# A change to a kernel

A Trainium2 kernel in Tile. Each change is traced through the code before it is run; then its result is given, and at the end why.

## The inputs

From the reference program:

~~~python
D_MODEL = 2048
BATCH = 1
SEQ = 512
DEPTH = 2
N_MIXERS = 2
N_FOX = (DEPTH + 1) // 2
N_RWKV = DEPTH // 2
FOX_HEAD_DIM = 64
FOX_HEADS = D_MODEL // FOX_HEAD_DIM
Q_BLOCK = 128
RWKV_HEAD_DIM = 64
RWKV_HEADS = D_MODEL // RWKV_HEAD_DIM
DECAY_LORA = max(32, int(round(1.8 * math.sqrt(D_MODEL) / 32)) * 32)
ICLR_LORA = max(32, int(round(1.8 * math.sqrt(D_MODEL) / 32)) * 32)
VRES_LORA = max(32, int(round(1.3 * math.sqrt(D_MODEL) / 32)) * 32)
N_SHIFT_MIX = 6
NORM_EPS = 1e-6
LNX_EPS = 64e-5
kernel_name = "fox_rwkv7_interleaved_adaln_trunk"
_drawn_inputs = setup_inputs
def setup_inputs(seed: int = 0) -> dict:
    key = jax.random.key(seed)
    ks = iter(jax.random.split(key, 40))
    D, H = D_MODEL, FOX_HEADS
    def nrm(shape, scale):
        return jax.random.normal(next(ks), shape, jnp.float32) * scale
    def uni(shape, lo, hi):
        return jax.random.uniform(next(ks), shape, jnp.float32, minval=lo, maxval=hi)
    return {
        "x": nrm((BATCH, SEQ, D), 1.0),
        "c": nrm((BATCH, D), 1.0),
        "norm_w": 1.0 + nrm((DEPTH, D), 0.02),
        "w_mod": nrm((DEPTH, D, 3 * D), D ** -0.5),
        "b_mod": nrm((DEPTH, 3 * D), 0.02),
        "fox_w_in": nrm((N_FOX, D, 4 * D + H), D ** -0.5),
        "fox_b_f": uni((N_FOX, H), 1.0, 4.0),
        "fox_q_norm_w": 1.0 + nrm((N_FOX, FOX_HEAD_DIM), 0.02),
        "fox_k_norm_w": 1.0 + nrm((N_FOX, FOX_HEAD_DIM), 0.02),
        "fox_w_out": nrm((N_FOX, D, D), D ** -0.5),
        "rwkv_mu": uni((N_RWKV, N_SHIFT_MIX, D), 0.0, 1.0),
        "rwkv_w_in": nrm((N_RWKV, 4, D, D), D ** -0.5),
        "rwkv_w0": uni((N_RWKV, D), -6.0, -1.0),
        "rwkv_w1": nrm((N_RWKV, D, DECAY_LORA), D ** -0.5),
        "rwkv_w2": nrm((N_RWKV, DECAY_LORA, D), 0.5 * DECAY_LORA ** -0.5),
        "rwkv_a0": nrm((N_RWKV, D), 0.1),
        "rwkv_a1": nrm((N_RWKV, D, ICLR_LORA), D ** -0.5),
        "rwkv_a2": nrm((N_RWKV, ICLR_LORA, D), 0.5 * ICLR_LORA ** -0.5),
        "rwkv_v0": nrm((N_RWKV, D), 0.1),
        "rwkv_v1": nrm((N_RWKV, D, VRES_LORA), D ** -0.5),
        "rwkv_v2": nrm((N_RWKV, VRES_LORA, D), 0.5 * VRES_LORA ** -0.5),
        "rwkv_k_k": 0.85 + nrm((N_RWKV, D), 0.02),
        "rwkv_k_a": 1.0 + nrm((N_RWKV, D), 0.02),
        "rwkv_r_k": nrm((N_RWKV, RWKV_HEADS, RWKV_HEAD_DIM), 0.1),
        "rwkv_lnx_w": 1.0 + nrm((N_RWKV, D), 0.02),
        "rwkv_lnx_b": nrm((N_RWKV, D), 0.02),
        "rwkv_w_out": nrm((N_RWKV, D, D), D ** -0.5),
    }
def setup_inputs(seed=0):
    import zlib
    import numpy as np
    out = dict(_drawn_inputs(seed))
    spreads = {}
    factors = {'norm_w': 3.114,
     'fox_q_norm_w': 8.0,
     'fox_k_norm_w': 8.0,
     'rwkv_a0': 3.169,
     'rwkv_v0': 2.924,
     'rwkv_lnx_w': 40.631,
     'rwkv_lnx_b': 39.123,
     'rwkv_k_k': 4.902,
     'rwkv_k_a': 2.676}
    for name, (base, spread) in spreads.items():
        noise = np.random.default_rng([zlib.crc32(name.encode()), seed]).standard_normal(out[name].shape)
        drawn = base * np.exp(spread * noise) if base else spread * noise
        out[name] = __import__('jax').numpy.asarray(drawn.astype(out[name].dtype))
    for name, factor in factors.items():
        out[name] = (out[name] * factor).astype(out[name].dtype)
    return out
~~~

## The kernel

This version passes the check below. Parts that the changes do not touch are left out, as marked.

~~~python
from contextlib import ExitStack, contextmanager
from heapq import heappop, heappush
import numpy as np
import concourse.bass as bass
import concourse.tile as tile
from concourse import mybir
from concourse.masks import make_identity
F = mybir.dt.float32
R = mybir.dt.float32r
AF = mybir.ActivationFunctionType
OP = mybir.AluOpType
AX = mybir.AxisListType
PSUM = bass.MemoryType.PSUM
DRAM = bass.MemoryType.DRAM
P = 128
T = 512
D = 2048
KT = D // P
WK = 4
H = 32
DH = 64
C = 64
NCH = T // C
LW, LA_, LV = 96, 96, 64
NS0 = 32 + 5 * P
NS1 = 6 * P
NL = LW + LA_ + LV
EDEC = float(np.exp(-0.5))
LN2 = float(np.log(2.0))
V_NW, V_BM, V_MU = 0, 2, 8
V_W0, V_A0, V_V0, V_KK, V_KA, V_RK, V_LW, V_LB = 14, 15, 16, 17, 18, 19, 20, 21
NV = 22
def wtiles(w):
    n = w.shape[1] // P
    return np.ascontiguousarray(w.reshape(KT, P, n, P).transpose(2, 1, 0, 3))
def lay(x, c, norm_w, w_mod, b_mod, fox_w_in, fox_b_f, fox_q_norm_w, fox_k_norm_w,
# ... lines 37 to 61 left out
    o["qkw"] = ac(np.stack([np.tile(fox_q_norm_w[0], 2), np.tile(fox_k_norm_w[0], 2)], 1))
# ... lines 63 to 65 left out
    def __init__(self, tc, engine):
        self.tc, self.engine, self.on, self.last, self.clock = tc, engine, False, None, None
    def __getattr__(self, name):
        f = getattr(self.engine, name)
        def issue(*a, **k):
            with ExitStack() as s:
                if self.on and self.last is not None:
                    s.enter_context(self.tc.issue_after(self.last.ins))
                self.last = f(*a, **k)
            if self.clock and name in ("matmul", "transpose"):
                o, n = a[0], 1
                for d in o.shape[1:]:
                    n *= d
                self.clock.t += (1 if a[2].dtype == R else 4) * n * o.shape[0] / P / 2400
            return self.last
        return issue
    @contextmanager
    def behind(self):
        on, self.on = self.on, True
        yield
        self.on = on
class Flow:
    def __init__(self):
        self.t, self.n, self.heap = 0, 0, []
    def start(self, at, task):
        self.n += 1
        heappush(self.heap, (at, self.n, task))
    def run(self):
        while self.heap and self.heap[0][0] <= self.t:
            at, _, task = heappop(self.heap)
            d = next(task, None)
            if d is not None:
                self.start(max(at, self.t - 0.8) + d, task)
    def drain(self):
        while self.heap:
            self.t = max(self.t, self.heap[0][0])
            self.run()
def body(ctx, tc, a, out, dbg=None, stop=0):
    nc = tc.nc
    pe, act, dve, pool, sp = (InOrder(tc, e) for e in (nc.tensor, nc.scalar, nc.vector,
                                                       nc.gpsimd, nc.sync))
    dbg = dbg or {}
    cp = ctx.enter_context(tc.tile_pool(name="cp", bufs=1))
    wp = ctx.enter_context(tc.tile_pool(name="wp", bufs=4))
# ... lines 110 to 112 left out
    def act_pool(name, bufs):
        ast.close()
        cur["a"] = ast.enter_context(tc.tile_pool(name=name, bufs=bufs, side="right",
                                                   reuse_waits="tile"))
    pst = ExitStack()
    ctx.callback(pst.close)
    def psum(name, **tags):
        pst.close()
        cur["p"] = pst.enter_context(tc.tile_pool(name=name, bufs=1, space=PSUM,
                                                  reuse_waits="tile"))
        cur["t"] = tags
        assert sum(tags.values()) <= 8
    dr = ctx.enter_context(tc.tile_pool(name="dr", bufs=1, space=DRAM))
    def bank(tag, bufs=None):
        return cur["p"].tile([P, T], F, tag=tag, bufs=cur["t"][tag], name=tag)
    vecs = cp.tile([P, NV, KT], F, name="vecs")
    sp.dma_start(vecs, a["vecs"])
    qkw = cp.tile([P, 2], F, name="qkw")
    sp.dma_start(qkw, a["qkw"])
    bf = cp.tile([32, 1], F, name="bf")
    sp.dma_start(bf, a["bf"])
    ident = cp.tile([P, P], F, name="ident")
    make_identity(nc, ident)
    blk = cp.tile([P, P], F, name="blk")
# ... lines 137 to 139 left out
    onesD = cp.tile([P, P], F, name="onesD")
    pool.memset(onesD, 1.0 / D)
    eps = cp.tile([P, 1], F, name="eps")
    pool.memset(eps, 1e-6)
    one = cp.tile([P, 1], F, name="one")
    pool.memset(one, 1.0)
    qwn = cp.tile([P, 1], F, name="qwn")
    pool.tensor_scalar(qwn, qkw[:, 0:1], DH ** -0.5, None, op0=OP.mult)
    bsc = cp.tile([P, 2, KT], F, name="bsc")
    for l in range(2):
        pool.tensor_scalar(bsc[:, l, :], vecs[:, V_BM + 3 * l + 1, :], 1.0, None, op0=OP.add)
    mraw = cp.tile([P, 6, 2 * KT], F, name="mraw")
    shift = cp.tile([P, 2, KT], F, name="shift")
    scale = cp.tile([P, 2, KT], F, name="scale")
    gate = cp.tile([P, 2, KT], F, name="gate")
    lneps = cp.tile([P, 1], F, name="lneps")
    pool.memset(lneps, 64e-5)
    nfloor = cp.tile([P, 1], F, name="nfloor")
    pool.memset(nfloor, -2.0 ** 26 * 1e-24 / DH)
    floor = cp.tile([P, 1], F, name="floor")
    pool.memset(floor, 2.0 ** 26 * 1e-24 / DH)
    oka = cp.tile([P, KT], F, name="oka")
    pool.tensor_scalar(oka, vecs[:, V_KA, :], -1.0, 1.0, op0=OP.mult, op1=OP.add)
    lnb = cp.tile([P, 1], F, name="lnb")
    pool.memset(lnb, 10.0 * LN2)
    center = cp.tile([P, P], F, name="center")
    pool.tensor_tensor(out=center, in0=ident, in1=blk, op=OP.subtract)
    blkr = cp.tile([P, P], R, name="blkr")
    act.activation(blkr, blk, AF.Copy)
    centerr = cp.tile([P, P], R, name="centerr")
    act.activation(centerr, center, AF.Copy)
    vfT = dr.tile([KT, P, T], F, name="vfT")
    x1d = dr.tile([KT, P, T], F, name="x1d")
    qrow = dr.tile([4, H, T], F, name="qrow")
    krow = dr.tile([4, H, T], F, name="krow")
    h1d = dr.tile([KT, P, T + 1], F, name="h1d")
    atd = dr.tile([KT, P, NCH, C], F, name="atd")
    bkd = dr.tile([KT, P, 2, NCH, C], F, name="bkd")
    qtd = dr.tile([KT, P, NCH, C], F, name="qtd")
    mld = dr.tile([4, P, 32, 32], F, name="mld")
    qld = dr.tile([4, P, 32, 32], F, name="qld")
    kTd = dr.tile([KT, P, T], F, name="kTd")
    ipd = dr.tile([KT, P, T], F, name="ipd")
    aad = dr.tile([KT, P, T], F, name="aad")
    svd = dr.tile([KT, P, T], F, name="svd")
    rTd = dr.tile([KT, P, T], F, name="rTd")
    vvd = dr.tile([KT, P, T], F, name="vvd")
    vtd = dr.tile([KT, T, P], F, name="vtd")
    ypd = dr.tile([KT, P, T], F, name="ypd")
    gd = dr.tile([KT, P, T], F, name="gd")
    mxd = dr.tile([3, KT, P, T], F, name="mxd")
    ogd = dr.tile([KT, P, T], F, name="ogd")
    zrd = dr.tile([KT, P, T], F, name="zrd")
    def act_hi(hi, src):
        act.activation(hi, src, AF.Copy)
    def split(hi, lo, src):
        act_hi(hi, src)
        dve.tensor_tensor(out=lo, in0=src, in1=hi, op=OP.subtract)
    def new_act(k):
        hi = cur["a"].tile([P, T], R, tag="hi", name="hi")
        lo = cur["a"].tile([P, T], R, tag="lo", name="lo")
        return hi, lo
    def wload(src, nk, m, tag="", pool_=None, bufs=None):
        q = pool_ or wp
        raw = q.tile([P, nk, m], F, tag="raw" + tag, name="raw", bufs=bufs or (3 if q is wp else None))
        sp.dma_start(raw, src)
        hi = q.tile([P, nk, m], R, tag="whi" + tag, name="whi", bufs=bufs)
        lo = q.tile([P, nk, m], R, tag="wlo" + tag, name="wlo", bufs=bufs)
        split(hi, lo, raw)
        return hi, lo
    def mm3(o, w, k, x, first, last, m0=0, m1=P):
        wh, wl = w
        xh, xl = x
        pe.matmul(o, wh[:, k, m0:m1], xh, start=first, stop=False)
        pe.matmul(o, wl[:, k, m0:m1], xh, start=False, stop=False)
        pe.matmul(o, wh[:, k, m0:m1], xl, start=False, stop=last)
    def proj(src, A):
        o = bank("pj")
        for h in range(0, KT, WK):
            w = wload(src[:, h:h + WK, :], WK, P)
            for k in range(WK):
                mm3(o, w, k, A[h + k], h + k == 0, h + k == KT - 1)
        return o
    mdone = set()
    def mod_unit(mp, cb, l, part, t):
        for h in range(2):
            s = slice(h * D // 2, (h + 1) * D // 2)
            w = mp.tile([P, D // 2], F, tag="wm", name="wm", bufs=3)
# ... lines 228 to 241 left out
    def silu_c(mp):
        cb = mp.tile([P, D], F, name="cb", bufs=1)
        sp.dma_start(cb, a["c"].broadcast_to([P, D]))
        i = act.activation(cb, cb, AF.Silu)
        return cb, i
    def table(name, after):
        with tc.issue_after(after.ins):
            i = act.preload_act_table_set(name)
        return tc.issue_after(i.ins)
    def rstd_of(q, src, e, ev, tag, refine=True, bufs=None):
        r = q.tile([P, T], F, tag=tag, name=tag, bufs=bufs)
        act.activation(r, src, AF.Ln, bias=e)
        act.activation(r, r, AF.Exp, scale=-0.5)
        if refine:
            u = q.tile([P, T], F, tag=tag + "u", name=tag + "u", bufs=1)
            dve.scalar_tensor_tensor(out=u, in0=src, scalar=ev, in1=r, op0=OP.add, op1=OP.mult)
            dve.scalar_tensor_tensor(out=u, in0=u, scalar=-0.5, in1=r, op0=OP.mult, op1=OP.mult)
            dve.scalar_tensor_tensor(out=r, in0=u, scalar=1.5, in1=r, op0=OP.add, op1=OP.mult)
        return r
    def load(q, src, tag, shape=(P, T), bufs=None):
        t = q.tile(list(shape), F, tag=tag, name=tag, bufs=bufs)
        sp.dma_start(t, src)
        return t
    freed, pos = set(), [0]
    def backbone(fl, tiles, at, ready, ends, lead=6):
        units = [(i, k) for i, t in enumerate(tiles) for k in range(t[4] if len(t) > 4 else 0, KT)]
        parts = [tiles[i][0][:, k:k + WK, :] for i, k in units[::WK]]
        ws = {}
        def fetch(i):
            raw = wp.tile([P, WK, P], F, tag="raw", name="raw", bufs=3)
            sp.dma_start(raw, parts[i])
            yield 3.5
            while ws and max(ws) < i - 1:
                yield 0.2
            hi = wp.tile([P, WK, P], R, tag="whi", name="whi")
            lo = wp.tile([P, WK, P], R, tag="wlo", name="wlo")
            act_hi(hi, raw)
            yield 1
            dve.tensor_tensor(out=lo, in0=raw, in1=hi, op=OP.subtract)
            ws[i] = hi, lo
        def ending(task, i):
            yield from task
            freed.add(i)
        for i in range(3):
            for _ in fetch(i):
                pass
        for i in range(3, len(parts)):
            at.setdefault(WK * (i - 3), []).append(fetch(i))
        for u, (i, k) in enumerate(units):
            src, acts, done, j = tiles[i][:4]
            first = u == 0 or units[u - 1][0] != i
            while first and i > 1 and i - 2 not in freed:
                fl.t += 0.2
                fl.run()
            if first:
                o = bank("pj")
                at.setdefault(u + max(0, KT - k - lead), []).append(ending(done(j, o, i), i))
            pos[0] = u
            for t in at.pop(u, ()):
                fl.start(fl.t, t)
            fl.run()
            while (id(acts), k) not in ready or u // WK not in ws:
                fl.t += 0.2
                fl.run()
            mm3(o, ws[u // WK], k % WK, acts[k], first, k == KT - 1)
            if k == KT - 1:
                ends.add(i)
    NZ = 9
    A = []
    act_pool("ap0", 16)
    psum("ps0", pj=2, ss=1, S=2, tr=2, pv=1)
    with ExitStack() as s0:
        lq = s0.enter_context(tc.tile_pool(name="lq", bufs=2, reuse_waits="tile"))
# ... lines 315 to 317 left out
        zq = zst.enter_context(tc.tile_pool(name="zs", bufs=1, side="right", reuse_waits="tile"))
        cbp = cst.enter_context(tc.tile_pool(name="cb", bufs=1, side="right", reuse_waits="tile"))
        zs = [zq.tile([P, T], F, name=f"zs{i}") for i in range(NZ)]
        with tc.tile_pool(name="st0", bufs=2, reuse_waits="tile") as q:
            xs = []
            for k in range(KT):
                x = q.tile([P, T], F, tag=f"r{k}", name=f"x{k}", bufs=1)
                sp.dma_start(x, a["xT"][k])
                xs.append(x)
            acc = q.tile([P, T], F, name="acc", bufs=1)
            act.activation(acc, xs[0], AF.Square)
            for k in range(1, KT):
                sq = q.tile([P, T], F, tag="sq", name="sq")
# ... lines 331 to 339 left out
            for k in range(KT):
# ... lines 341 to 344 left out
                xn = q.tile([P, T], F, tag="xn", name="xn")
# ... lines 346 to 355 left out
                for j in range(NZ):
# ... lines 357 to 362 left out
                    else:
                        z = q.tile([P, T], F, tag="zt", name="zt")
                        act.activation(z, o, AF.Copy)
                        pool.tensor_tensor(out=zs[j], in0=zs[j], in1=z, op=OP.add)
        fl = Flow()
        freed.clear()
        ends, cut, lock, sdone, odone, gdone, ready = (set() for _ in range(7))
# ... lines 370 to 372 left out
        q = sq0.enter_context(tc.tile_pool(name="at", bufs=2, reuse_waits="tile"))
        cmask = q.tile([P, T], F, name="cmask", bufs=1)
# ... lines 375 to 377 left out
        def until(i):
            while i is not None and i not in ends:
                yield 0.2
        def norm(j, i, o, e):
# ... lines 382 to 385 left out
            sq = q.tile([P, T], F, tag="sq", name="sq", bufs=1)
            act.activation(sq, o, AF.Square)
            yield 0.6
            h = q.tile([P, T], R, tag="sqh", name="h", bufs=1)
            l = q.tile([P, T], R, tag="sql", name="l", bufs=1)
# ... lines 391 to 398 left out
            r = q.tile([P, T], F, tag="rs", name="rs", bufs=1)
# ... lines 400 to 402 left out
            u = q.tile([P, T], F, tag="rsu", name="rsu", bufs=1)
# ... lines 404 to 407 left out
            t = q.tile([P, T], F, tag="t", name="t")
# ... lines 409 to 414 left out
        HS = (slice(0, 64), slice(64, 128))
        OFF = [0, 1, 3, 6]
        def gates(fp):
            u, e, lf = (q.tile([P, T], F, tag="Sm", name=n, bufs=3)[0:32] for n in "uel")
# ... lines 419 to 426 left out
            on, cum = (q.tile([P, T], F, tag=f"pT{i}0", name="on", bufs=1)[0:32]
# ... lines 428 to 432 left out
            for i, (sg, row, r0) in enumerate(((1.0, qrow, 2), (-1.0, krow, 0))):
                hr = q.tile([P, T], R, tag=f"k1{i}", name="cr", bufs=1)[0:32]
                pr = q.tile([P, 10 * P], F, tag="pr", name="cs")
# ... lines 436 to 445 left out
        def score(qk, pr, i):
# ... lines 447 to 449 left out
            S = bank("S")
# ... lines 451 to 453 left out
            Sm = q.tile([P, T], F, tag="Sm", name="Sm", bufs=3)
            mx = q.tile([P, 3], F, tag="mx", name="mx", bufs=6)
# ... lines 456 to 463 left out
            rc = q.tile([P, 1], F, tag="rc", name="rc", bufs=4)
            dve.reciprocal(rc, mx[:, 2:3])
            pool.tensor_scalar(pi, pi, rc, 1.0, op0=OP.mult, op1=OP.mult)
        def pair(j):
# ... lines 468 to 470 left out
            qs, ks = (q.tile([68, 2, T], R, tag=n + "2", name=n + "2", bufs=1) for n in "qk")
# ... lines 472 to 474 left out
            for h in range(2):
                s, t = HS[h], HS[1 - h]
                q1, k1 = (q.tile([P, T], R, tag=f"{n}1{h}", name=n + "1", bufs=1)
# ... lines 478 to 493 left out
            for h in range(2):
                prs.append(q.tile([P, 10 * P], F, tag="pr", name="pr"))
# ... lines 496 to 503 left out
            for h in range(2):
                ts = []
                for b in range(4):
# ... lines 507 to 512 left out
                    t = q.tile([P, m], F, tag=f"pT{h}{b}", name="pT", bufs=1)
# ... lines 514 to 528 left out
            t = lq.tile([P, T], F, tag="og", name="og")
# ... lines 530 to 533 left out
        def values(j, o, e):
            yield from until(e)
            vT = q.tile([P, T], F, tag="vT", name="vT", bufs=1)
# ... lines 537 to 543 left out
            v = q.tile([P, 4, P], F, tag="vt", name="vt")
# ... lines 545 to 547 left out
        def first():
            t = lq.tile([P, T], F, tag="z", name="k0")
            act.activation(t, st[2], AF.Copy)
            fl.start(fl.t, norm(0, 0, st[1], None))
            fl.start(fl.t + 0.4, gates(st[0]))
            yield 4
            fl.start(fl.t, norm(0, 1, t, None))
            fl.start(fl.t, values(0, st[3], None))
            yield 4
            fl.start(fl.t, norm(1, 0, st[4], None))
            yield 3
            fl.start(fl.t, norm(1, 1, st[5], None))
        def zfin(j, o, e):
            yield from until(e)
            z = q.tile([P, T], F, tag="zt", name="zt", bufs=2)
            act.activation(z, o, AF.Copy)
            yield 0.6
            pool.tensor_tensor(out=zs[j], in0=zs[j], in1=z, op=OP.add)
            yield 1.5
            sp.dma_start(zrd[j], zs[j])
        def mods(us):
            for u in us:
                fl.start(fl.t, mod_unit(q, cb, *u))
                yield MOD
        def zed(j, o, e):
            z = lq.tile([P, T], F, tag="z", name="z")
# ... lines 574 to 605 left out
        def gatings():
# ... lines 607 to 612 left out
            xp.append(s0.enter_context(tc.tile_pool(name="x1", bufs=1)))
            gz.append(gst.enter_context(tc.tile_pool(name="gz", bufs=1, reuse_waits="tile")))
            for j in range(KT - 2):
                while j not in zdone:
                    yield 0.2
                fl.start(fl.t, gate0(j))
                yield G0
        def halve(k, g):
            G.append(new_act(k))
            act_hi(G[k][0], g)
            yield 0.6
            dve.tensor_tensor(out=G[k][1], in0=g, in1=G[k][0], op=OP.subtract)
            ready.add((id(G), k))
        def gated_act(k):
            while k not in gdone:
                yield 0.2
            yield from halve(k, gs[k])
        def output(j, o, e):
            xr = load(lq, a["xT"][j], "z")
            yield from until(e)
            x = xp[0].tile([P, T], F, name=f"x1{j}")
            dve.scalar_tensor_tensor(out=x, in0=o, scalar=gate[:, 0, j:j + 1], in1=xr,
                                     op0=OP.mult, op1=OP.add)
            sp.dma_start(x1d[j], x)
            x1.append(x)
            if j == 0:
                act.preload_act_table_set("natural_log_exp_and_others")
                acc.append(xp[0].tile([P, T], F, name="acc"))
                act.activation(acc[0], x, AF.Square)
            else:
                sq = lq.tile([P, T], F, tag="og", name="sq")
                act.activation(sq, x, AF.Square)
                if j == KT - 1:
                    acc.append(sq)
                    return
                pool.tensor_tensor(out=acc[0], in0=acc[0], in1=sq, op=OP.add)
        SCORE, MOD, G0 = 2.0, 8.5, 2
        G, x1, acc, xp, gz = [], [], [], [], []
        free = {"g0": 4}
        gs = {}
# ... lines 653 to 659 left out
        fl.start(0, mods([(0, 2, t) for t in range(KT)] + [(1, 1, t) for t in range(KT)] +
                         [(1, 0, t) for t in range(KT)] + [(1, 2, t) for t in range(KT)]))
        fl.start(0, gatings())
        tiles = [(a["wz"][j], A, zfin, j, KT - WK) for j in range(NZ)]
        tiles.append((a["wv"][1], A, values, 1))
        for j in range(2, KT):
            for i, w in enumerate(("wq", "wk")):
                tiles.append((a[w][j], A, lambda j, o, e, i=i: norm(j, i, o, e), j))
            tiles.append((a["wv"][j], A, values, j))
        tiles += [(a["wz"][j], A, zed, j) for j in range(NZ, KT)]
        at = {}
        nu = KT * len(tiles) - NZ * (KT - WK)
        for k in range(KT - 2):
            at.setdefault(nu - 16 + k, []).append(gated_act(k))
        ready |= {(id(A), k) for k in range(KT)}
        tiles += [(a["wo0"][j], G, output, j) for j in range(KT)]
        backbone(fl, tiles, at, ready, ends)
        fl.drain()
        gst.close()
        for e in (pe, dve, act):
            e.on = False
        ss = bank("ss")
        for i, t in enumerate(acc):
            pe.matmul(ss, onesD, t, start=i == 0, stop=i == 1)
        r1 = xp[0]
# ... lines 685 to 689 left out
        A = []
        ks = [bank(t) for t in ("pj", "pj", "x", "x", "S", "S")]
        with tc.tile_pool(name="st1", bufs=2, reuse_waits="tile") as q:
            for k in range(KT):
                xn = q.tile([P, T], F, tag="xn", name="xn")
                dve.scalar_tensor_tensor(out=xn, in0=x1[k], scalar=scale[:, 1, k:k + 1],
                                         in1=rstd1, op0=OP.mult, op1=OP.mult)
                hp = q.tile([P, T + 1], F, tag="hp", name="hp")
# ... lines 698 to 702 left out
                d = q.tile([P, T], F, tag="d", name="d")
                dve.tensor_tensor(out=d, in0=hp[:, 0:T], in1=hp[:, 1:], op=OP.subtract)
                m = q.tile([P, T], F, tag="m", name="m")
# ... lines 706 to 708 left out
                for i, n in ((1, 0), (2, 5)):
                    m = q.tile([P, T], F, tag=f"m{n}", name="m")
                    act.activation(m, d, AF.Copy, scale=vecs[:, V_MU + n, k:k + 1])
                    pool.tensor_tensor(out=m, in0=m, in1=hp[:, 1:], op=OP.add)
                    sp.dma_start(mxd[i, k], m)
                for i, o in enumerate(ks):
                    mm3(o, w, 0, A[k], k == 0, k == KT - 1, i * P, (i + 1) * P)
    def col(v, j):
        return vecs[:, v, j:j + 1]
    def c3(t):
        return t.rearrange("p (c t) -> p c t", c=NCH)
    fl = Flow()
    NK = KT - len(ks)
    UR = NK * KT
    UV = UR + KT * KT
    UZ = UV + KT * KT
    UO = UZ + KT * KT
    mq = ctx.enter_context(tc.tile_pool(name="mq", bufs=2, reuse_waits="tile"))
    pools = ExitStack()
    ctx.callback(pools.close)
    q = pools.enter_context(tc.tile_pool(name="kq", bufs=2, reuse_waits="tile"))
    rms = []
    tables = ExitStack()
    ctx.callback(tables.close)
    tab = set()
    ends, ups, vd, qd, rd, yd, zd = (set() for _ in range(7))
    def until(i):
        while i not in ends:
            yield 0.2
    NHP = 5
    free = {"m": NHP, "eN": 1, "bk": 1, "B": 1, "gab": 12, "qt": 5, "half": 4, "prk": 2, "sv": 1}
    rings = {"S": {}, "x": {}}
    def need(tag):
        r = rings[tag]
        while len(r) > 1 and r[len(r) - 2] > fl.t:
            yield 0.2
        r[len(r)] = 1e9
        return len(r) - 1
    def read(tag, n):
        rings[tag][n] = fl.t + 0.7
    def means(q, w, x, th, tl):
        hi = q.tile([P, T], R, tag=th, name="mhi")
        lo = q.tile([P, T], R, tag=tl, name="mlo")
        act_hi(hi, x)
        yield 0.6
        dve.tensor_tensor(out=lo, in0=x, in1=hi, op=OP.subtract)
        yield 1.8
        n = yield from need("S")
        ss = bank("S")
        pe.matmul(ss, w, hi, start=True, stop=False)
        pe.matmul(ss, w, lo, start=False, stop=True)
        return ss, n
    def take(tag):
        while not free[tag]:
            yield 0.2
        free[tag] -= 1
    def mixed(i, to, k):
        yield from take("m")
        while (i, k) not in premixed:
            yield 0.2
        m = load(mq, mxd[i, k], "hp", bufs=NHP)
        yield 2
        while len(to) < k or pos[0] < (UV, UR, UZ)[i] - 16 + k:
            yield 0.2
        to.append(new_act(k))
        act_hi(to[k][0], m)
        yield 0.5
        dve.tensor_tensor(out=to[k][1], in0=m, in1=to[k][0], op=OP.subtract)
        ready.add((id(to), k))
        free["m"] += 1
    premixed = {(i, k) for i in (1, 2) for k in range(KT)}
    def keep(j, o):
        t = mq.tile([P, T], F, tag="z", name="kt")
        act.activation(t, o, AF.Copy)
        yield 1.5
        sp.dma_start(kTd[j], t)
    lspan = ((0, LW), (LW, LW + LA_), (LW + LA_, NL))
    lb, la = [], []
    def lora_k(q, k):
        if k == 0:
            lb.extend(bank(t) for t in "SSy")
        hp = load(mq, h1d[k], "hp", (P, T + 1), bufs=NHP)
        raw = load(q, a["lora"][k], "rawl", (P, NL))
        yield 4
        wh = q.tile([P, 1, NL], R, tag="whl", name="whl")
        wl = q.tile([P, 1, NL], R, tag="wll", name="wll")
        act_hi(wh[:, 0], raw)
        ns = (1, 4, 3)
        ms = [q.tile([P, T], F, tag=f"m{n}", name="m", bufs=1 + (n == 3)) for n in ns]
        d = q.tile([P, T], F, tag="d", name="d")
        pool.tensor_tensor(out=d, in0=hp[:, 0:T], in1=hp[:, 1:], op=OP.subtract)
        ts = [tuple(q.tile([P, T], R, tag=f"m{x}{n}", name="m" + x) for x in "hl") for n in ns]
# ... lines 801 to 823 left out
    def lora_act(q):
        for o, (m0, m1), fn, nm in zip(lb, lspan, (AF.Tanh, AF.Copy, AF.Copy), "wav"):
            t = q.tile([m1 - m0, T], F, tag="t", name="t", bufs=1)
            act.activation(t, o[0:m1 - m0], fn)
            h = q.tile([m1 - m0, T], R, tag=nm + "h", name=nm + "h", bufs=1)
            l = q.tile([m1 - m0, T], R, tag=nm + "l", name=nm + "l", bufs=1)
            split(h, l, t)
            la.append((h, l))
    uw = {}
    def lora_w(q, g, n):
        nm, rows = (("w2", LW), ("a2", LA_), ("v2", LV))[n]
        raw = load(q, a[nm][:, g * T:(g + 1) * T], "w2r", (rows, T), bufs=3)
        wh = q.tile([rows, T], R, tag="w2h", name="w2h", bufs=6)
        wl = q.tile([rows, T], R, tag="w2l", name="w2l", bufs=6)
        yield 5
        act_hi(wh, raw)
        yield 1.2
        dve.tensor_tensor(out=wl, in0=raw, in1=wh, op=OP.subtract)
        yield 1.2
        uw[g, n] = wh, wl
    def lora_up(q, j, n):
        while (j // 4, n) not in uw:
            yield 0.2
        v = (V_W0, V_A0, V_V0)[n]
# ... lines 848 to 853 left out
        t = q.tile([P, T], F, tag="sig", name="sig", bufs=3)
        yield 0.7
        i = act.activation(t, o, AF.Sigmoid, bias=col(v, j))
        if n == 0:
            yield 0.8
            ip = q.tile([P, T], F, tag="ip", name="ip")
# ... lines 860 to 867 left out
    def values(j, o, e):
# ... lines 869 to 872 left out
        sv = load(vq, svd[j], "sv", bufs=1)
# ... lines 874 to 887 left out
        vt = vq.tile([P, 4, P], F, tag="vt", name="vt", bufs=1)
# ... lines 889 to 895 left out
    def keys(q, j):
# ... lines 897 to 900 left out
        sq = q.tile([P, T], F, tag="sq", name="sq")
        act.activation(sq, kt, AF.Square, scale=col(V_KK, j))
        eI = eIs[0]
# ... lines 904 to 908 left out
        t = q.tile([P, T], F, tag="t", name="t")
# ... lines 910 to 913 left out
        eN = q.tile([P, NCH, C], F, tag="eN", name="eN")
        act.activation(eN, c3(ip), AF.Exp, scale=EDEC)
        yield 2
        kk = q.tile([P, NCH, C], F, tag="kk", name="kk")
        dve.scalar_tensor_tensor(out=kk, in0=c3(kt), scalar=col(V_KK, j), in1=c3(t),
                                 op0=OP.mult, op1=OP.mult)
        at = q.tile([P, NCH, C], F, tag="at", name="at", bufs=2)
# ... lines 921 to 925 left out
        bk = q.tile([P, 2, NCH, C], F, tag="bk", name="bk")
# ... lines 927 to 934 left out
        dve.tensor_tensor(out=bk[:, 1], in0=kk, in1=eN, op=OP.mult)
        free["eN"] += 1
        yield 1
        sp.dma_start(atd[j], at)
        sp.dma_start(bkd[j], bk)
        yield from take("gab")
        gab = q.tile([P, 2, 4, C], F, tag="gab", name="gab", bufs=12)
        for h in range(2):
            s = slice(64 * h, 64 * h + 64)
            n = yield from need("S")
            g = bank("S")
            for c in range(4):
                pe.matmul(g[:, c * P:(c + 1) * P],
                          bk[s, 0, 2 * c:2 * c + 2].rearrange("p c t -> p (c t)"),
                          at[s, 2 * c:2 * c + 2].rearrange("p c t -> p (c t)"),
                          start=True, stop=True)
            yield 0.7
# ... lines 952 to 971 left out
    def invert(q, grp):
        yield 3
        m = q.tile([P, 32, 32], F, tag="lane", name="lane", bufs=2)
        sp.dma_start(m, mld[grp])
        for s in range(1, 31):
            n = 31 - s
            t = q.tile([P, s, n], F, tag="lt", name="lt")
# ... lines 979 to 990 left out
    def inverse(q, j):
# ... lines 992 to 995 left out
        RS = (slice(0, 32), slice(32, 64)), (slice(64, 96), slice(96, 128))
# ... lines 997 to 1002 left out
        t11 = q.tile([P, NCH, 32], F, tag="t11", name="t11", bufs=2)
# ... lines 1004 to 1007 left out
        us = q.tile([P, NCH, 32], F, tag="us", name="us", bufs=2)
# ... lines 1009 to 1038 left out
    HS = (slice(0, 64), slice(64, 128))
    OS = (slice(64, 128), slice(0, 64))
    QP, GP, staged = [], [], {}
    HC = NCH // 2
    def stage(q, j):
        eI = q.tile([P, NCH, C + 1], F, tag="eI", name="eI", bufs=2)
        rt = load(q, rTd[j], "rt", bufs=2)
        bk = q.tile([P, NCH, 2, C], F, tag="bk", name="bk", bufs=2)
# ... lines 1047 to 1051 left out
        dec = q.tile([P, NCH], F, tag="dec", name="dec", bufs=3)
        yield from take("prk")
        prk = q.tile([P, NCH, C], F, tag="prk", name="prk", bufs=2)
        sp.dma_start(prk, ipd[j].rearrange("p (c t) -> p c t", c=NCH))
        rv = c3(rt)
        for cc in range(2):
            yield from take("half")
            cs = slice(HC * cc, HC * cc + HC)
            L, SV = ([q.tile([P, HC] + w, F, tag=f"{n}{h}", name=f"{n}{h}", bufs=4)
# ... lines 1061 to 1079 left out
    def stage_half(q, j, cc, L, SV, qp, gp, bk, eI, rv, dec, prk):
# ... lines 1081 to 1122 left out
        for h in range(2):
# ... lines 1124 to 1130 left out
            t = q.tile([P, HC, C], F, tag=f"tok{h}", name="tok", bufs=4)
# ... lines 1132 to 1142 left out
        bv = q.tile([P, T], F, tag="bv", name="bv", bufs=2)
# ... lines 1144 to 1149 left out
    def hop():
        n = fl.t // HOP
        while fl.t // HOP == n:
            yield 0.1
    def chain(q, j):
        active.add(j)
        y = bank("y")
        for c in range(NCH):
# ... lines 1158 to 1170 left out
            xs = q.tile([P, C], F, tag="xs", name="xs", bufs=4)
# ... lines 1172 to 1202 left out
        ys = q.tile([P, T], F, tag="ys", name="ys")
# ... lines 1204 to 1206 left out
        while j not in staged:
# ... lines 1208 to 1211 left out
        dc = q.tile([P, T], F, tag="ys", name="dc")
        sq = q.tile([P, T], F, tag="sq", name="sq", bufs=2)
# ... lines 1214 to 1234 left out
    def recept(j, o, e):
        yield from until(e)
        t = mq.tile([P, T], F, tag="z", name="r")
        act.activation(t, o, AF.Copy)
        yield 1.5
        sp.dma_start(rTd[j], t)
        rd.add(j)
    def gated(j, o, e):
        yield from until(e)
        z = mq.tile([P, T], F, tag="z", name="z")
# ... lines 1245 to 1247 left out
        while j not in yd:
# ... lines 1249 to 1257 left out
        else:
            while len(G) < j:
                yield 0.2
            yield from halve(j, z)
    def halve(k, g):
        G.append(new_act(k))
        act_hi(G[k][0], g)
        yield 0.6
        dve.tensor_tensor(out=G[k][1], in0=g, in1=G[k][0], op=OP.subtract)
        ready.add((id(G), k))
    def gated_act(k):
        while k not in zd:
            yield 0.2
        g = load(mq, gd[k], "hp", bufs=NHP)
        yield 3
        yield from halve(k, g)
    def output(j, o, e):
        x = load(mq, x1d[j], "m", bufs=2)
        yield from until(e)
        dve.scalar_tensor_tensor(out=x, in0=o, scalar=gate[:, 1, j:j + 1], in1=x,
                                 op0=OP.mult, op1=OP.add)
        sp.dma_start(out[j], x)
    def kept(j, o, e):
        yield from until(e)
        yield from keep(j, o)
    STW = 5
    DG, DINV = (3,), 25
    HOP = 2.15
    INV, KEY = 50, 9.8
    def side(q):
# ... lines 1288 to 1296 left out
        q = pools.enter_context(tc.tile_pool(name="uq", bufs=2, reuse_waits="tile"))
        for n in range(3):
            fl.start(fl.t, lora_w(q, 0, n))
        rmask = q.tile([P, NCH, C], F, name="rmask", bufs=1)
# ... lines 1301 to 1304 left out
        yield 2
        for j in range(KT):
            for n in range(3):
                if j % 4 == 0 and j < KT - 4:
                    fl.start(fl.t, lora_w(q, j // 4 + 1, n))
                fl.start(fl.t, lora_up(q, j, n))
                yield 0.8
        while len(ups) < 3 * KT:
            yield 0.2
        yield 3
        pools.close()
        kp = pools.enter_context(tc.tile_pool(name="kp", bufs=1, reuse_waits="tile"))
        eIs.append(kp.tile([P, NCH, C + 1], F, name="eI"))
        for i in range(5):
            qts.append(kp.tile([P, NCH, C], F, name=f"qt{i}"))
# ... lines 1320 to 1331 left out
        rk = pools.enter_context(tc.tile_pool(name="rk", bufs=1, reuse_waits="tile"))
        vqs.append(rk)
        for i in range(4):
            QP.append([rk.tile([P, HC, C], F, name=f"QP{i}{h}") for h in range(2)])
            GP.append([rk.tile([P, HC, C], F, name=f"GP{i}{h}") for h in range(2)])
# ... lines 1337 to 1339 left out
        def stages():
            for j in range(KT):
                while j not in rd:
                    yield 0.2
                yield from stage(rk, j)
        fl.start(fl.t, stages())
        due = 0
        for j in range(KT):
# ... lines 1348 to 1352 left out
            if "v" in dbg:
                print("chain", j, fl.t, len(ends))
            fl.start(fl.t, chain(rk, j))
            yield 0.1
    vqs = []
    fl.start(0, side(q))
    Av, Ar, Az, G = [], [], [], []
    ready = {(id(A), k) for k in range(KT)}
    at = {}
    for k in range(KT):
        for i, (u, to) in enumerate(((UV, Av), (UR, Ar), (UZ, Az))):
            at.setdefault(u - 22 + k, []).append(mixed(i, to, k))
        if k < KT - 2:
            at.setdefault(UO - 17 + k, []).append(gated_act(k))
    tiles = [(a["wk1"][j], A, kept, j) for j in range(KT - NK, KT)]
    tiles += [(a["wr"][j], Ar, recept, j) for j in range(KT)]
    tiles += [(a["wv1"][j], Av, values, j) for j in range(KT)]
    tiles += [(a["wz1"][j], Az, gated, j) for j in range(KT)]
    tiles += [(a["wo1"][j], G, output, j) for j in range(KT)]
    for e in (pe, dve, act):
        e.on = True
    pe.clock = fl
    freed.clear()
    backbone(fl, tiles, at, ready, ends)
    fl.drain()
def build(nc, arrays, dbg=(), stop=0):
    a = {k: nc.dram_tensor("in_" + k, v.shape, mybir.dt.from_np(v.dtype),
                           kind="ExternalInput").ap() for k, v in arrays.items()}
    out = nc.dram_tensor("out_0_dram", (KT, P, T), F, kind="ExternalOutput").ap()
    d = {k: nc.dram_tensor("dbg_" + k, s, F, kind="ExternalOutput").ap() for k, s in dbg}
    with tile.TileContext(nc) as tc, ExitStack() as ctx:
        body(ctx, tc, a, out, d, stop)
    return out
def kernel(**inputs):
    import concourse.bacc as bacc
    from concourse.bass_utils import run_bass_kernel_spmd
    arrays = lay(**{k: np.asarray(v) for k, v in inputs.items()})
    nc = bacc.Bacc("TRN2", target_bir_lowering=False, num_devices=1)
    build(nc, arrays)
    r = run_bass_kernel_spmd(nc, [{"in_" + k: v for k, v in arrays.items()}], core_ids=[0])
    o = r.results[0]["out_0_dram"]
    return np.ascontiguousarray(o.reshape(D, T).T)[None]
~~~

## The check

Each version is built for the chip and then run in the instruction-level simulator with its race detector on. The run must end, and the outputs must be finite and agree with the reference within bounds. A version can fail by a data race, a semaphore race, a deadlock, NaN or inf, wrong values, a read of memory that it has not written, or a refusal by the build. The simulator fills memory that was never written with NaN and refuses most reads of bytes that still belong to an earlier tile. Tile gives a tile its slot at its first write; tiles of one tag take their slots in the order in which the code first writes them, while other ready work may be reordered; a deadlock over slots is found when the kernel is built.

## Change 1, to the kernel above

~~~diff
--- before.py
+++ after.py
@@ -262,48 +262,66 @@
         t = q.tile(list(shape), F, tag=tag, name=tag, bufs=bufs)
         sp.dma_start(t, src)
         return t
-    freed, pos = set(), [0]
-    def backbone(fl, tiles, at, ready, ends, lead=6):
-        units = [(i, k) for i, t in enumerate(tiles) for k in range(t[4] if len(t) > 4 else 0, KT)]
-        parts = [tiles[i][0][:, k:k + WK, :] for i, k in units[::WK]]
+    freed, spent = set(), set()
+    PLEAD = 4
+    def backbone(fl, tiles, at, ready, ends, pairs=(), lead=6):
+        units, i = [], 0
+        while i < len(tiles):
+            us = [[(n, k) for k in range(t[4] if len(t) > 4 else 0, KT)]
+                  for n, t in enumerate(tiles[i:i + 1 + (i in pairs)], i)]
+            units += us[0][:PLEAD] if len(us) > 1 else us[0]
+            for u, v in zip(us[0][PLEAD:], us[1] if len(us) > 1 else ()):
+                units += [u, v]
+            if len(us) > 1:
+                units += us[1][KT - PLEAD:]
+            i += len(us)
+        starts = {}
+        for i, k in units:
+            starts.setdefault((i, k // WK), (i, k))
+        parts = list(starts)
         ws = {}
-        def fetch(i):
+        def fetch(n):
+            i, h = parts[n]
             raw = wp.tile([P, WK, P], F, tag="raw", name="raw", bufs=3)
-            sp.dma_start(raw, parts[i])
+            sp.dma_start(raw, tiles[i][0][:, h * WK:h * WK + WK, :])
             yield 3.5
-            while ws and max(ws) < i - 1:
+            while n and parts[n - 1] not in ws:
                 yield 0.2
             hi = wp.tile([P, WK, P], R, tag="whi", name="whi")
             lo = wp.tile([P, WK, P], R, tag="wlo", name="wlo")
             act_hi(hi, raw)
             yield 1
             dve.tensor_tensor(out=lo, in0=raw, in1=hi, op=OP.subtract)
-            ws[i] = hi, lo
+            ws[parts[n]] = hi, lo
         def ending(task, i):
             yield from task
             freed.add(i)
-        for i in range(3):
-            for _ in fetch(i):
+        for n in range(3):
+            for _ in fetch(n):
                 pass
-        for i in range(3, len(parts)):
-            at.setdefault(WK * (i - 3), []).append(fetch(i))
-        for u, (i, k) in enumerate(units):
+        for n in range(3, len(parts)):
+            at.setdefault(starts[parts[n - 3]], []).append(fetch(n))
+        last = {id(t[1]): i for i, t in enumerate(tiles)}
+        banks, seen = {}, set()
+        for i, k in units:
             src, acts, done, j = tiles[i][:4]
-            first = u == 0 or units[u - 1][0] != i
+            first = i not in seen
             while first and i > 1 and i - 2 not in freed:
                 fl.t += 0.2
                 fl.run()
             if first:
-                o = bank("pj")
-                at.setdefault(u + max(0, KT - k - lead), []).append(ending(done(j, o, i), i))
-            pos[0] = u
-            for t in at.pop(u, ()):
+                seen.add(i)
+                banks[i] = bank("pj")
+                at.setdefault((i, max(k, KT - lead)), []).append(ending(done(j, banks[i], i), i))
+            for t in at.pop((i, k), ()):
                 fl.start(fl.t, t)
             fl.run()
-            while (id(acts), k) not in ready or u // WK not in ws:
+            while (id(acts), k) not in ready or (i, k // WK) not in ws:
                 fl.t += 0.2
                 fl.run()
-            mm3(o, ws[u // WK], k % WK, acts[k], first, k == KT - 1)
+            mm3(banks[i], ws[i, k // WK], k % WK, acts[k], first, k == KT - 1)
+            if last[id(acts)] == i:
+                spent.add((id(acts), k))
             if k == KT - 1:
                 ends.add(i)
     NZ = 9
@@ -623,10 +641,12 @@
             yield 0.6
             dve.tensor_tensor(out=G[k][1], in0=g, in1=G[k][0], op=OP.subtract)
             ready.add((id(G), k))
-        def gated_act(k):
-            while k not in gdone:
-                yield 0.2
-            yield from halve(k, gs[k])
+        def gathering():
+            for k in range(KT - 2):
+                while k not in gdone or (id(A), k) not in spent:
+                    yield 0.1
+                fl.start(fl.t, halve(k, gs[k]))
+                yield 0.3
         def output(j, o, e):
             xr = load(lq, a["xT"][j], "z")
             yield from until(e)
@@ -668,12 +688,11 @@
             tiles.append((a["wv"][j], A, values, j))
         tiles += [(a["wz"][j], A, zed, j) for j in range(NZ, KT)]
         at = {}
-        nu = KT * len(tiles) - NZ * (KT - WK)
-        for k in range(KT - 2):
-            at.setdefault(nu - 16 + k, []).append(gated_act(k))
+        n = len(tiles)
+        at[n - 2, 0] = [gathering()]
         ready |= {(id(A), k) for k in range(KT)}
         tiles += [(a["wo0"][j], G, output, j) for j in range(KT)]
-        backbone(fl, tiles, at, ready, ends)
+        backbone(fl, tiles, at, ready, ends, {n - 2, n} if 1 else ())
         fl.drain()
         gst.close()
         for e in (pe, dve, act):
@@ -719,10 +738,6 @@
         return t.rearrange("p (c t) -> p c t", c=NCH)
     fl = Flow()
     NK = KT - len(ks)
-    UR = NK * KT
-    UV = UR + KT * KT
-    UZ = UV + KT * KT
-    UO = UZ + KT * KT
     mq = ctx.enter_context(tc.tile_pool(name="mq", bufs=2, reuse_waits="tile"))
     pools = ExitStack()
     ctx.callback(pools.close)
@@ -762,20 +777,23 @@
         while not free[tag]:
             yield 0.2
         free[tag] -= 1
-    def mixed(i, to, k):
-        yield from take("m")
-        while (i, k) not in premixed:
-            yield 0.2
-        m = load(mq, mxd[i, k], "hp", bufs=NHP)
-        yield 2
-        while len(to) < k or pos[0] < (UV, UR, UZ)[i] - 16 + k:
-            yield 0.2
+    def mixed(i, to, old, k, m):
+        while len(to) < k or k and (id(old), k - 1) not in spent:
+            yield 0.1
         to.append(new_act(k))
         act_hi(to[k][0], m)
         yield 0.5
-        dve.tensor_tensor(out=to[k][1], in0=m, in1=to[k][0], op=OP.subtract)
+        e = pool if (k + 1) % (2, 2, 99)[i] == 0 else dve
+        e.tensor_tensor(out=to[k][1], in0=m, in1=to[k][0], op=OP.subtract)
         ready.add((id(to), k))
         free["m"] += 1
+    def mixing(i, to, old):
+        for k in range(KT):
+            while (i, k) not in premixed:
+                yield 0.2
+            yield from take("m")
+            fl.start(fl.t + 2, mixed(i, to, old, k, load(mq, mxd[i, k], "hp", bufs=NHP)))
+            yield 0.1
     premixed = {(i, k) for i in (1, 2) for k in range(KT)}
     def keep(j, o):
         t = mq.tile([P, T], F, tag="z", name="kt")
@@ -835,7 +853,7 @@
         raw = load(q, a[nm][:, g * T:(g + 1) * T], "w2r", (rows, T), bufs=3)
         wh = q.tile([rows, T], R, tag="w2h", name="w2h", bufs=6)
         wl = q.tile([rows, T], R, tag="w2l", name="w2l", bufs=6)
-        yield 5
+        yield 6.5
         act_hi(wh, raw)
         yield 1.2
         dve.tensor_tensor(out=wl, in0=raw, in1=wh, op=OP.subtract)
@@ -937,6 +955,7 @@
         yield 1
         sp.dma_start(atd[j], at)
         sp.dma_start(bkd[j], bk)
+        yield 1.5
         yield from take("gab")
         gab = q.tile([P, 2, 4, C], F, tag="gab", name="gab", bufs=12)
         for h in range(2):
@@ -1265,12 +1284,18 @@
         yield 0.6
         dve.tensor_tensor(out=G[k][1], in0=g, in1=G[k][0], op=OP.subtract)
         ready.add((id(G), k))
-    def gated_act(k):
-        while k not in zd:
-            yield 0.2
-        g = load(mq, gd[k], "hp", bufs=NHP)
-        yield 3
+    def gated_act(k, g):
+        while len(G) < k or k and (id(Az), k - 1) not in spent:
+            yield 0.1
         yield from halve(k, g)
+        free["m"] += 1
+    def gathering():
+        for k in range(KT - 2):
+            while k not in zd:
+                yield 0.2
+            yield from take("m")
+            fl.start(fl.t + 2.5, gated_act(k, load(mq, gd[k], "hp", bufs=NHP)))
+            yield 0.1
     def output(j, o, e):
         x = load(mq, x1d[j], "m", bufs=2)
         yield from until(e)
@@ -1302,7 +1327,7 @@
         pool.memset(rmask[:, :, 0:1], 0.0)
         rms.append(rmask)
         lora_act(q)
-        yield 2
+        yield 3.5
         for j in range(KT):
             for n in range(3):
                 if j % 4 == 0 and j < KT - 4:
@@ -1359,11 +1384,6 @@
     Av, Ar, Az, G = [], [], [], []
     ready = {(id(A), k) for k in range(KT)}
     at = {}
-    for k in range(KT):
-        for i, (u, to) in enumerate(((UV, Av), (UR, Ar), (UZ, Az))):
-            at.setdefault(u - 22 + k, []).append(mixed(i, to, k))
-        if k < KT - 2:
-            at.setdefault(UO - 17 + k, []).append(gated_act(k))
     tiles = [(a["wk1"][j], A, kept, j) for j in range(KT - NK, KT)]
     tiles += [(a["wr"][j], Ar, recept, j) for j in range(KT)]
     tiles += [(a["wv1"][j], Av, values, j) for j in range(KT)]
@@ -1373,7 +1393,11 @@
         e.on = True
     pe.clock = fl
     freed.clear()
-    backbone(fl, tiles, at, ready, ends)
+    n0, n1, n2, n3 = NK, NK + KT, NK + 2 * KT, NK + 3 * KT
+    for n, task in ((n0, mixing(1, Ar, A)), (n1, mixing(0, Av, Ar)), (n2, mixing(2, Az, Av)),
+                    (n3, gathering())):
+        at[n - 2, 0] = [task]
+    backbone(fl, tiles, at, ready, ends, {n - i for n in (n0, n1, n2, n3) for i in (0, 2)})
     fl.drain()
 def build(nc, arrays, dbg=(), stop=0):
     a = {k: nc.dram_tensor("in_" + k, v.shape, mybir.dt.from_np(v.dtype),
~~~

### Trace

1. Hunks in order.
- `backbone`: `pos` gives way to `spent`. The keys of `at` become `(i, k)` pairs, and two tiles may interleave after `PLEAD = 4` units. Weight parts are keyed `(i, k // WK)`. Touches tags `raw` (3), `whi`/`wlo` (4) and the `pj` banks (2).
- Phase one: `gated_act` becomes `gathering`, which refills 14 of the 16 `hi`/`lo` slots; pairs are `{n-2, n}`.
- `UR`..`UO` are dropped. `mixed` is split into `mixing` and `mixed`, with loads under `hp` (5) and some subtractions on `pool`.
- Yields: 5 to 6.5 in `lora_w`, 1.5 added in `keys`, 2 to 3.5 in `side`.
- Phase two: `gated_act` and `gathering` now count `free["m"]`, and the `at` keys are tuples.

2. Unit order of a pair starting at i. `us[0][:4]` gives (i,0..3). The zip gives (i,4),(i+1,0) up to (i,15),(i+1,11). `us[1][KT - PLEAD:]` gives (i+1,12..15). That is 4+24+4 = 32 units, each once. Phase one reaches `n-2` singly, then takes n-2/n-1 and n/n+1. Phase two has NK = 10, so pairs start at 8, 10, 24, 26, 40, 42, 56, 58, and none straddles another. No unit is lost.

3. Is each product given the right weights? Parts by first use are p0=(i,0), p1=(i,1), p2=(i+1,0), p3=(i,2), p4=(i+1,1), p5=(i,3), p6=(i+1,2), p7=(i+1,3). The DMA reads `h * WK:h * WK + WK` of tile i, and the matmul reads `ws[i, k // WK]` at `k % WK`. The short `zfin` tiles start at k=12, giving h=3, columns 12..15. The match is exact.

4. Do the two open accumulation groups disturb each other? `banks[i] = bank("pj")` gives each tile its own PSUM tile of [128,512] fp32, a full 2 KiB bank. The Trainium skill (PSUM) states that a first matmul clears bits only over its own bank. `first` is `i not in seen`, computed before `seen.add(i)`, so start is set once per tile. The last unit has `k == KT - 1`. Two banks carry two groups.

5. Can bank reuse hang? Tile i+1 opens after (i,4) and waits for i-1 in `freed`. The ending of i-1 began at (i-1,10), and its `until` is met at (i-1,15), already issued. Tile i+2 waits for i, whose last unit was also issued. For n+1 in phase one, the ending of n-1 is `zed(15)`, partly unseen. Its G append can only need earlier G entries, and `gathering` fills the first 14 of those once `gdone` holds, their `spent` marks being already set. The key `(i, max(k, KT - lead))` is (i,10), or (i,12) for short tiles, and is visited every time.

6. Weight slots: `fetch(n)` starts at the first unit of part n-3 and reuses the slot of n-4. Last-use positions are p0 3, p1 10, p2 11, p3 18, p4 19, p5 26, p6 27, p7 31. The fetch of p5 starts at position 5, and its `act_hi` comes at least 3.5 us later. A unit costs 3*512/2400 = 0.64 us, so five units take 3.2 us and position 10 is issued before 3.5 us only when side matmuls add less than 0.3 us. With side matmuls the write can be traced before the read at position 10. The fetches of p7 and of the part after p8 have the same margin. The others start after the last use.

7. Is that early trace a wrong read? No: the slot's release depends on all its readers, so the write waits for the matmul at position 10. Can it be a deadlock? ACT and PE are both chained by `issue_after`. A cycle needs a PE instruction traced between the early `act_hi` and position 10 that waits for work queued behind that `act_hi`. The window is about one or two units. The matmul at position 10 itself uses p1, already in `ws`. The question remains for side tasks.

8. Activation slots, phase one. `while k not in gdone or (id(A), k) not in spent` holds G[k] until the last tile using A has issued unit k. `last[id(A)]` is n-1. First trip: G[0] after (n-1,0). Middle: G[7] after (n-1,7). Last: G[13] after (n-1,13). This is stricter than the old start at the unit itself, where `halve` came before the matmul. `G.append` stays in order because each `halve` is started at `fl.t` with 0.3 between.

9. Activation slots, phase two. `mixed` waits only for `(id(old), k - 1)`, and for k=0 not at all. With k=0, `mixing` starts at (n-2,0) and `act_hi` comes 2 us later, about position 4, while (n-1,0) is position 5. For k=1 the write may be traced after position 5, and the reader (n-1,1) is position 7. ACT would then wait up to two units for PE if entry k took the slot of `old[k]`. Are the awaited matmuls independent of later ACT work? The fetch of (n-1,0) starts four units before (n-2,0), so its `act_hi` comes at about +0.9 and its subtraction at about +1.9, before +2. The bank of n-3 is evacuated by `keep` or `recept` right after its `until`, or, for the third mix, by the DVE operations of `values` within about 1.4 us of it. So the backbone's own cycle does not close.

10. Side work in that window. `means` has 0.6 + 1.8 = 2.4 us between its `act_hi` and its matmul. `keys` has 1 + 1.5 us after the `bk` product, and `side` now has 3.5 us after `lora_act`. These gaps exceed two bare units, 1.28 us. The longer yields move in the direction that keeps PE from consuming a result queued behind a waiting ACT. `chain`, `stage_half` and `inverse` are left out, so their gaps cannot be measured. This stays a possible deadlock, not shown.

11. Are identities stale in `spent`, which is never cleared? The old `A` and `G` lists are held by the old `tiles` while the new `A` and `Av, Ar, Az, G` are created, so no new list takes an old id. `tiles` is rebound afterwards. This closes.

12. `hp` slots: five `free["m"]` units. `mixing` takes one before `load`, and `mixed` returns it after the subtraction is traced. The new `gathering` takes and `gated_act` returns likewise. For k=0..4 the holders wait on `spent` of k-1, which the backbone reaches without them, so k=5 obtains a unit. `gated(14)` and `gated(15)` append after `len(G) >= j`. Entry 13 needs `zd` 13 and (Az,12), both reached by tile 57.

13. Pool subtraction: `(k + 1) % (2, 2, 99)[i] == 0` sends odd k of mixes 0 and 1 to `pool`. The operands `m`, `hi` and `lo` are all in SBUF, which GpSimd may access. Each core handles its own partitions of data written by ACT or DMA, ordered by semaphores. `ready` is added after the instruction is traced.

14. Phase-one `output(0)` and `output(1)`: the loads come at positions 16 and 25 and the ends at 26 and 31. `acc[0]` is therefore made before j=1 adds to it, and `x1.append` keeps order.

15. Weighing. No wrong index, bank or unwritten read was found. The only live fault is a cycle between the chained ACT and PE queues, from step 6 or step 9, and the visible gaps are longer than the bare windows. The riskiest access is `act_hi(to[k][0], m)` traced before the last read of `old[k]`. What closes it is the slot wait together with `(id(old), k - 1) not in spent`. The forecast is a pass, with deadlock as the main alternative.

Verdict before the run: it passes the check (chance of passing: 66 in 100).

### Result

The version deadlocked.

~~~text
DeadlockException: Deadlock detected!
Tile m_24658 (needed by I-24659, InstDMACopy from kernel.py::74) is waiting for a slot of tag 'm' (without tag= or offset=, a tile's tag is its name) of pool 'mq' (bufs=2); all of that tag's slots are held by m_24532, m_24573.
Tile eI_21096 (needed by I-21259, InstMemset from kernel.py::74) is waiting for a slot of tag 'eI' (without tag= or offset=, a tile's tag is its name) of pool 'rk' (bufs=2); all of that tag's slots are held by eI_20190, eI_20708.
Tile whi_20501 (needed by I-20503, InstActivation from kernel.py::74) is waiting for a slot of tag 'whi' (without tag= or offset=, a tile's tag is its name) of pool 'wp' (bufs=4); all of that tag's slots are held by whi_20177, whi_20309, whi_20346, whi_20466.
Tile L0_20630 (needed by I-20634, InstDMACopy from kernel.py::74) is waiting for a slot of tag 'L0' (without tag= or offset=, a tile's tag is its name) of pool 'rk' (bufs=4); all of that tag's slots are held by L0_19700, L0_19808, L0_20125, L0_20263.
Tile L1_20631 (needed by I-20643, InstDMACopy from kernel.py::74) is waiting for a slot of tag 'L1' (without tag= or offset=, a tile's tag is its name) of pool 'rk' (bufs=4); all of that tag's slots are held by L1_19701, L1_19809, L1_20126, L1_20264.
Tile SV0_20632 (needed by I-20649, InstDMACopy from kernel.py::74) is waiting for a slot of tag 'SV0' (without tag= or offset=, a tile's tag is its name) of pool 'rk' (bufs=4); all of that tag's slots are held by SV0_19702, SV0_19810, SV0_20127, SV0_20265.
Tile SV1_20633 (needed by I-20650, InstDMACopy from kernel.py::74) is waiting for a slot of tag 'SV1' (without tag= or offset=, a tile's tag is its name) of pool 'rk' (bufs=4); all of that tag's slots are held by SV1_19703, SV1_19811, SV1_20128, SV1_20266.
Tile sv_20685 (needed by I-20686, InstDMACopy from kernel.py::74) is waiting for a slot of tag 'sv' (without tag= or offset=, a tile's tag is its name) of pool 'rk' (bufs=1); all of that tag's slots are held by sv_20312.
[cut]
~~~

## Trying a fix

Steps 6 and 7 found this fault. `whi_20501` is the lowest tile printed as waiting. The four holders `whi_20177`, `whi_20309`, `whi_20346`, `whi_20466` show the uneven spacing of paired fetches. A repair can trace each refill after its slot's last matmul. The message is cut.

~~~diff
--- before.py
+++ after.py
@@ -280,5 +280,5 @@
             starts.setdefault((i, k // WK), (i, k))
         parts = list(starts)
-        ws = {}
+        ws, over = {}, set()
         def fetch(n):
             i, h = parts[n]
@@ -286,5 +286,5 @@
             sp.dma_start(raw, tiles[i][0][:, h * WK:h * WK + WK, :])
             yield 3.5
-            while n and parts[n - 1] not in ws:
+            while n and (parts[n - 1] not in ws or n > 3 and parts[n - 4] not in over):
                 yield 0.2
             hi = wp.tile([P, WK, P], R, tag="whi", name="whi")
@@ -321,4 +321,6 @@
                 fl.run()
             mm3(banks[i], ws[i, k // WK], k % WK, acts[k], first, k == KT - 1)
+            if k % WK == WK - 1:
+                over.add((i, k // WK))
             if last[id(acts)] == i:
                 spent.add((id(acts), k))
@@ -779,5 +781,5 @@
         free[tag] -= 1
     def mixed(i, to, old, k, m):
-        while len(to) < k or k and (id(old), k - 1) not in spent:
+        while len(to) < k or (id(old), k) not in spent:
             yield 0.1
         to.append(new_act(k))
@@ -1280,4 +1282,6 @@
             yield from halve(j, z)
     def halve(k, g):
+        while (id(Az), k) not in spent:
+            yield 0.1
         G.append(new_act(k))
         act_hi(G[k][0], g)
@@ -1286,5 +1290,5 @@
         ready.add((id(G), k))
     def gated_act(k, g):
-        while len(G) < k or k and (id(Az), k - 1) not in spent:
+        while len(G) < k:
             yield 0.1
         yield from halve(k, g)
~~~

Part n-4 is finished before part n is first used (p1 at 10 against p5 at 20, p3 at 18 against p7 at 28), so the new wait cannot stall the backbone. Activation refills now follow unit k of the last reader, which precedes their own first use, entries 14 and 15 of G included. PE then never needs ACT work queued behind these writes. The risk is shifted timing: another early ACT, DVE or bank wait in the left-out side tasks may surface. Chance of passing: 66 in 100.

The patched version passed the check.

The run confirms that the first deadlock is gone and that no second fault shows; the patched version was not run on a chip. The `over` wait removes the early refill. The message fits it: `whi_20501` comes close behind `whi_20466`, as the second fetch of a couple does. The hunks in `mixed`, `gated_act` and `halve` are not proven, since no run tested them alone. They add order that no run shows to be needed, and give up the change's one-unit head start of those refills. "PE then never needs ACT work queued behind these writes" is too wide: later matmuls do need it, those that the writes wait for do not. "entries 14 and 15 of G included" holds in phase two; the first `halve` has no such wait, and its entry 14, likely made in the left-out lines of `zed`, is another place where a refill may be traced before its slot's last reader; no run shows a fault there.

## Why change 1 failed

Before the change, `fetch(i)` started at unit `WK * (i - 3)`, just after part i-4 had its last matmul, so every reader of the slot was already traced. `starts[parts[n - 3]]` keeps no such order where part n-3 is the second of two parts that start on adjacent units (p2, p4 and p6 of step 3, for the fetches of p5, p7 and the part after p8), and `yield 3.5` does not look at the slot's last reader. The deciding rule, in-order chaining through `issue_after` plus slot release by readers, comes from the code and the message. The PE instruction that closes the cycle is not named; a side-task matmul in phase two is likely.

On a chip. The build stops while the instructions are being ordered, so no program exists and nothing reaches a chip.

The trace in hindsight. Step 10 went wrong. Steps 6 and 7 had found the early `act_hi`, the slot and the shape of the cycle, but step 10 left it as "not shown" and leaned on gaps such as 2.4 us, which "exceed two bare units, 1.28 us". Step 7's window of "about one or two units" rests on the same bare count.

That comparison lets only backbone matmuls move the clock. The printed line `(1 if a[2].dtype == R else 4) * n * o.shape[0] / P / 2400` charges plain fp32 side matmuls fourfold. The four gram matmuls in `keys`, each 128 columns, add 4*4*128/2400, about 0.85 us, in one task step. The waits `fl.t += 0.2` move it too. The margin counted in step 6 is only 0.3 us, and nothing in `fetch` ties it to the last reader. Comparing with the old `WK * (i - 3)` would have shown a structural guarantee replaced by a delay.

Step 15 also went wrong: it named `act_hi(to[k][0], m)` of step 9 the riskiest access, ahead of the weight refill of step 6, and forecast a pass from the same bare windows. The patched version orders both, so its run does not show whether the early write in `mixed` was a fault by itself.

To carry over. When a change interleaves the readers of a slot ring, recompute for each refill the last reader of the slot it reuses. On queues chained in trace order, either trace that reader before the refill, or show that nothing traced between the two, nor the reader itself, waits for work queued behind the refill. A modelled delay shows neither.
